# A change to a kernel

A Trainium2 kernel in raw Bass. Each change is traced through the code before it is run; then its result is given, and at the end why.

## The inputs

From the reference program:

~~~python
D_MODEL = 1024
BATCH = 1
SEQ = 1024
DEPTH = 2
CHUNK = 64
EPS = 1e-6
CONV_WIDTH = 3
CONV_DIM = D_MODEL // 2
RET_HEADS = 4
RET_HEAD_DIM = (D_MODEL // 2) // RET_HEADS
RET_DIM = RET_HEADS * RET_HEAD_DIM
ROPE_THETA = 10000.0
SB_HEADS = 8
SB_HEAD_DIM = D_MODEL // SB_HEADS
SB_DIM = SB_HEADS * SB_HEAD_DIM
SB_BLOCK = 128
FFN_MULT_OF = 256
D_FF = -(-8 * D_MODEL // (3 * FFN_MULT_OF)) * FFN_MULT_OF
EVEN_IN = 3 * CONV_DIM + 4 * RET_DIM
N_EVEN = (DEPTH + 1) // 2
N_ODD = DEPTH // 2
kernel_name = 'hybrid_conv_retention_stickbreaking_adaln_trunk'
_drawn_inputs = setup_inputs
def setup_inputs(seed: int = 0) -> dict:
    key = jax.random.key(seed)
    ks = jax.random.split(key, 17)
    def nrm(k, shape, fan_in, mult=1.0):
        return jax.random.normal(k, shape, jnp.float32) * (mult * fan_in ** -0.5)
    def gain(k, shape):
        return 1.0 + 0.02 * jax.random.normal(k, shape, jnp.float32)
    return {
        'x': jax.random.normal(ks[0], (BATCH, SEQ, D_MODEL), jnp.float32),
        'c': jax.random.normal(ks[1], (BATCH, D_MODEL), jnp.float32),
        'ada_w': nrm(ks[2], (DEPTH, D_MODEL, 6 * D_MODEL), D_MODEL, 0.5),
        'ada_b': 0.02 * jax.random.normal(ks[3], (DEPTH, 6 * D_MODEL), jnp.float32),
        'norm_mix_g': gain(ks[4], (DEPTH, D_MODEL)),
        'norm_ffn_g': gain(ks[5], (DEPTH, D_MODEL)),
        'ev_w_in': nrm(ks[6], (N_EVEN, D_MODEL, EVEN_IN), D_MODEL),
        'ev_conv_w': nrm(ks[7], (N_EVEN, CONV_WIDTH, CONV_DIM), CONV_WIDTH),
        'ev_ret_norm_g': gain(ks[8], (N_EVEN, RET_DIM)),
        'ev_w_out': nrm(ks[9], (N_EVEN, CONV_DIM + RET_DIM, D_MODEL), CONV_DIM + RET_DIM),
        'od_w_qkv': nrm(ks[10], (N_ODD, D_MODEL, 3 * SB_DIM), D_MODEL),
        'od_q_norm_g': gain(ks[11], (N_ODD, SB_HEAD_DIM)),
        'od_k_norm_g': gain(ks[12], (N_ODD, SB_HEAD_DIM)),
        'od_w_out': nrm(ks[13], (N_ODD, SB_DIM, D_MODEL), SB_DIM),
        'ffn_w_gate': nrm(ks[14], (DEPTH, D_MODEL, D_FF), D_MODEL),
        'ffn_w_up': nrm(ks[15], (DEPTH, D_MODEL, D_FF), D_MODEL),
        'ffn_w_down': nrm(ks[16], (DEPTH, D_FF, D_MODEL), D_FF),
    }
def setup_inputs(seed=0):
    import zlib
    import numpy as np
    out = dict(_drawn_inputs(seed))
    spreads = {}
    factors = {'norm_mix_g': 4.834,
     'norm_ffn_g': 25.08,
     'ev_ret_norm_g': 64.0,
     'od_q_norm_g': 200.0,
     'od_k_norm_g': 200.0,
     'od_w_qkv': 4.283,
     'od_w_out': 4.28}
    for name, (base, spread) in spreads.items():
        noise = np.random.default_rng([zlib.crc32(name.encode()), seed]).standard_normal(out[name].shape)
        drawn = base * np.exp(spread * noise) if base else spread * noise
        out[name] = __import__('jax').numpy.asarray(drawn.astype(out[name].dtype))
    for name, factor in factors.items():
        out[name] = (out[name] * factor).astype(out[name].dtype)
    return out
~~~

## The kernel

This version passes the check below. Parts that the changes do not touch are left out, as marked.

~~~python
from contextlib import ExitStack
import concourse.bass as bass
from concourse import mybir
F32 = mybir.dt.float32
F32R = mybir.dt.float32r
ALU = mybir.AluOpType
ACT = mybir.ActivationFunctionType
P = 128
T = 1024
D = 1024
KT = D // P
H = 512
NH = T // H
# ... lines 14 to 19 stand in the diff
SB_HEADS = 8
EPS = 1e-6
HEAD = 128
MOD = 6 * KT
SILU_SET = 18
LN_EXP_SET = 6
BANKS = 4
# ... lines 27 to 33 left out
ADA_PIECES = 4
# ... lines 35 to 67 left out
for _u in range(UNITS):
# ... lines 69 to 72 left out
    RET_MISC += [("stat", _u), ("ada", _u)]
# ... lines 74 to 76 left out
ZRING = 3
SRING = 3
OUT_FILL = {6: 3, 7: 3, 8: 3, 9: 3, 10: 2, 11: 2}
BEGUN = 2
PHASES = [
    ("start", 1, dict(step=8, misc=2)),
    ("norm0", 1, dict(misc=2)),
    ("conv", 2, dict(slab=6, step=12, misc=1, ada=4)),
    ("ret", 1, dict(slab=16, step=32, misc=len(RET_MISC), ada=32)),
    ("out0", 1, dict(slab=8, step=16)),
    ("norm1", 1, dict(misc=2)),
    ("ffa0", 1, dict()),
    ("ffb0", 1, dict(slab=22, step=112, misc=10, ada=40)),
    ("norm2", 1, dict(misc=2)),
    ("qkv0", 1, dict(slab=3, step=6, misc=6)),
    ("heads", 3, dict(slab=6, step=12, misc=12)),
    ("head6", 1, dict(slab=3, step=6, misc=6)),
    ("head7", 1, dict()),
    ("out1", 1, dict(slab=8, step=16)),
    ("norm3", 1, dict(misc=2)),
# ... lines 97 to 100 left out
class Counts:
    def __init__(self):
        self.base, self.per, total = {}, {}, {}
        self.bank_base, reads = {}, [0] * BANKS
        for name, iters, per in PHASES:
# ... lines 106 to 108 left out
            assert iters == 1 or steps % nb == 0
# ... lines 110 to 116 left out
def build(nc, a):
# ... lines 118 to 120 left out
    with ExitStack() as ctx:
# ... lines 122 to 126 left out
        XO, HO, WO, RO, QO, CO = 0, 32 * KB, 96 * KB, 144 * KB, 152 * KB, 200 * KB
        xT = at("xT", XO, [KT, T])
# ... lines 129 to 134 left out
        consts = at("consts", CO, [7, P])
# ... lines 136 to 140 left out
        mod = at("mod", CO + 6784, [2 * MOD])
        modA = at("modA", CO + 7168, [4, KT])
        c_e = at("c_e", CO + 7296, [KT])
        c_act = at("c_act", CO + 7328, [KT])
# ... lines 145 to 220 left out
        ada_first = [at(f"ada_first{n}", (WO + 16 * KB, HO + 48 * KB, HO + 32 * KB, WO + 32 * KB)[n], [KT, 4 * P]) for n in range(FIRST_ADA)]
        first_acc = [ada_acc, at("ada_acc1", QO + 20 * KB, [4, P])]
# ... lines 223 to 225 left out
        psG = ctx.enter_context(nc.psum_tensor("psG", [P, BANKS, H], F32))
        psZ = ctx.enter_context(nc.psum_tensor("psZ", [P, 2, H], F32))
        psO = ctx.enter_context(nc.psum_tensor("psO", [P, H], F32))
        psM = ctx.enter_context(nc.psum_tensor("psM", [P, H], F32))
# ... lines 230 to 232 left out
        x_bank = [psG[:, 3], psZ[:, 1]]
# ... lines 234 to 240 left out
        x_nat_in = [sem(f"x_nat_in{n}") for n in range(NH)]
# ... lines 242 to 246 left out
        x_turned = sem("x_turned")
        x_copied = sem("x_copied")
# ... lines 249 to 258 left out
        misc_done = sem("misc_done")
        misc_read = sem("misc_read")
        ada_first_in = [sem(f"ada_first_in{n}") for n in range(2 * FIRST_ADA)]
        ada_first_sum = sem("ada_first_sum")
# ... lines 263 to 352 left out
        first_scale = sem("first_scale")
# ... lines 354 to 362 left out
        def M(phase, i, k):
            return C.at("misc", phase, i, k)[1] + 1
# ... lines 365 to 370 left out
        def half(h):
            return slice(H * h, H * h + H)
# ... lines 373 to 376 left out
        def slab_src(phase, i, s):
# ... lines 378 to 388 left out
            first = {"qkv0": 0, "heads": 1, "head6": 7}[phase]
# ... lines 390 to 426 left out
        def first(i):
            return isinstance(i, int) and i == 0
# ... lines 429 to 497 left out
        def _(sp):
            def ada(phase, i, k):
                static, n = C.at("ada", phase, i, k)
                sp.wait_ge(ada_step, ADA_FREE + 2 * n - 2)
                sp.sem_inc(sp_turn, 1)
                g, part = divmod(k, ADA_PIECES)
                c = ada_cols_of(phase, i, g)
                l = c // MOD if phase == "ret" else 0
                rows = w["ada_w"][l][2 * P * part:2 * P * part + 2 * P, bass.ds((c - l * MOD) * P, ADA_COLS)]
                sp.dma_start(ada_raw[static % 2][:], rows.rearrange("(k p) c -> p k c", p=P)).then_inc(ada_in[static % 2], 16)
            def load_x(n):
                sp.dma_start(x_nat[:, 4 * n:4 * n + 4, :],
                             x_in[0, 4 * P * n:4 * P * n + 4 * P].rearrange("(t p) d -> p t d", p=P)).then_inc(x_nat_in[n], 16)
            def first_ada(g):
                for q in range(2):
                    rows = w["ada_w"][0][4 * P * q:4 * P * q + 4 * P]
                    sp.dma_start(ada_first[g][:, 4 * q:4 * q + 4], cols(rows, g * 4 * P, 4 * P)).then_inc(ada_first_in[2 * g + q], 16)
            load_x(0)
            first_ada(0)
            first_ada(2)
# ... lines 518 to 527 left out
            def f_spill(l, i, e):
# ... lines 529 to 531 left out
                sp.dma_start(f_dram[2 * i + f, :, :, half(h)].rearrange("q p t -> p q t"), stg.bitcast(F32)).then_inc(fs_out[e % 2], 16)
# ... lines 533 to 542 left out
            def x_again(l, h):
                sp.wait_ge(fp_done, f_prod(l, PAIRS - 1, 5 if h else 7) + 1)
                sp.wait_ge(fx_out, 48 * (l + 1))
                sp.dma_start(x_old[:, 1 - h], x_dram.rearrange("k p t -> p k t")[:, :, half(h)]).then_inc(fx_back[h], 16)
            def slab_load(phase, i, s):
                static, n = C.at("slab", phase, i, s)
                ahead = (phase, s) in (("ffb0", 1), ("ffb1", 1), ("qkv0", 0))
                sp.wait_ge(slab_ready, n + 1 + ahead)
                sp.sem_inc(sp_turn, 1)
                sp.dma_start(slab_ap(raw_of(phase, s, static)[:], phase, s), slab_src(phase, i, s)).then_inc(raw_in[static % RAW], 16)
            def o_store(hd, h):
                sp.wait_ge(o_split_lo, 2 + 2 * hd + h + 1)
                for q in range(2):
                    sp.dma_start(o_dram[q][hd, :, half(h)], s_osp[h][q][:].bitcast(F32)).then_inc(o_stored[h], 16)
            def o_fetch(h):
                sp.wait_ge(gemm_done, G("head6", 0, 5))
                sp.wait_ge(o_stored[h], ONE + 32 * (KT - 1))
                for q in range(2):
                    sp.dma_start(hT[q][:, h, 0:KT - 1].bitcast(F32), o_dram[q][0:KT - 1, :, half(h)].rearrange("k p t -> p k t")).then_inc(o_back[h], 16)
            def gate_up(l):
# ... lines 563 to 578 left out
                slab_load(f"ffb{l}", 0, 0)
                x_again(l, 1)
                slab_load(f"ffb{l}", 0, 1)
                x_again(l, 0)
                f_spill(l, i, 1)
                hid_load(l, 1)
                sp.wait_ge(fe_t12, 2 * f_later(l, i) + 2)
# ... lines 586 to 591 stand in the diff
                    for s in range(3, P_):
                        for pair in HID_BEFORE.get(s, ()):
                            hid_load(int(phase[-1]), pair)
                        slab_load(phase, 0, s)
                    continue
                def body(i):
                    for s in range(P_):
                        slab_load(phase, i, s)
                        stored = o_event(O_AFTER, phase, i, s)
                        if stored:
# ... lines 602 to 620 stand in the diff
            for t in range(4):
                out_copied(sp, 2 * t)
                out_copied(sp, 2 * t + 1)
                sp.dma_start(out[0, P * t:P * t + P, :], out_nat[t][:]).then_inc(out_done, 16)
            for e in (8, 9, 10, 11, 12, 14):
                out_copied(sp, e)
                to, got = out_part(e)
# ... lines 628 to 630 left out
        def _(pool):
# ... lines 632 to 648 left out
            for phase, iters, P_ in STREAM:
                def body(i):
                    for s in range(P_):
                        static, n = C.at("slab", phase, i, s)
                        slot, raw = slot_w(SLOT(phase, s)), raw_of(phase, s, static)
                        earlier = o_event(O_BEFORE, phase, i, s)
                        if earlier:
                            o_split(*earlier)
                        pool.wait_ge(raw_in[static % RAW], (static // RAW + 1) * 16 + i * (P_ // RAW * 16))
                        pool.wait_ge(slab_used, n + 1 + SLOTS - WINDOW[phase][s])
# ... lines 659 to 665 stand in the diff
                            pool.wait_ge(r_pv, RT * UNITS)
                        if phase == "out0" and s == 7:
                            pool.wait_ge(r_olo, UNITS)
                            for h in range(NH):
                                pool.wait_ge(ret_stored[h], 32 * (RET_HEADS - 1))
                        if phase in ("ffb0", "ffb1") and s < 2:
                            pool.wait_ge(fw_ready, f_block(int(phase[-1]), PAIRS, 0))
# ... lines 673 to 695 left out
                if phase == "heads":
                    for i in range(iters):
                        body(i)
                else:
                    loop(pool, iters, body)
        last = lambda phase: C.base[phase]["step"]
        @block.tensor
        def _(pe):
# ... lines 704 to 706 left out
            def three(o, st, mv, first, end, **kw):
                mm = nc.tensor.matmul(o, st[0], mv[0], start=first, stop=False, **kw)
                if owed:
                    mm.then_inc(slab_used, 1)
# ... lines 711 to 713 left out
            def misc(phase, i, k, mms):
                pe.wait_ge(misc_read, M(phase, i, k) - 1)
                for mm in mms:
                    got = mm()
                got.then_inc(misc_done, 1)
            def proj(phase, i, s, slab, h, src, sub=0, kts=KT, part=None, ready=None, only=None):
# ... lines 720 to 727 left out
                for k in ks:
# ... lines 729 to 731 left out
                    mm = three(psG[:, b], [q[:, k, cs] for q in wk],
                               [q[:, h, k] for q in src], k == 0, k == kts - 1)
                if ks[-1] == kts - 1:
                    mm.then_inc(gemm_done, 1)
# ... lines 736 to 744 left out
            def ada_group(phase, i):
                def one(g, mk):
                    pieces = C.at("ada", phase, i, ADA_PIECES * (g + 1))[1]
                    pe.wait_ge(ada_step, ADA_FREE + 2 * pieces)
                    misc(phase, i, mk, [lambda k=k: nc.tensor.matmul(
                        psM[:, k:k + 1], ada_acc[:, k], consts[:, 5, 0:1], start=True, stop=True)
                        for k in range(4)])
                return one
            def norm_pe(norm, h):
                g = 2 * int(norm[-1]) + h
                pe.wait_ge(n_add, KT * (g + 1))
                misc(norm, 0, norm_misc(norm, h) - norm_misc(norm, 0), [lambda: nc.tensor.matmul(psM[:], ones_mean, n_sum[:], start=True, stop=True)])
            pe.wait_ge(const_in, 16 * 9)
            misc("start", 0, 0, [lambda: nc.tensor.transpose(psM[:, 0:P], vecA_raw[:], ident)])
            misc("start", 0, 1, [lambda: nc.tensor.transpose(psM[:, 0:26], vecB_raw[0:26, :], consts[0:26, 0, 0:26])])
            def x_root_pe(h):
                pe.wait_ge(x_dg, 4 * h + 4)
# ... lines 762 to 780 stand in the diff
                        for s in slabs:
# ... lines 782 to 797 stand in the diff
            def conv(i):
                for j in range(2):
                    if i == j == 0:
                        first_conv()
                        continue
                    for h in range(NH):
                        for s in range(3):
                            proj("conv", i, 6 * j + 3 * h + s, 3 * j + s, h, hT)
                            if h == 1:
                                if (j, s) != (1, 2):
                                    used("conv", i, 6 * j + 3 + s)
                ada_group("conv", i)(0, 0)
            conv(0)
            conv(1)
# ... lines 812 to 817 left out
            def v_turn(u):
                bank_wait(pe, "ret", 0, 4 * u)
                misc("ret", 0, RET_MISC.index(("v", u)), [lambda j=j: nc.tensor.transpose(
                    psM[:, P * j:P * j + P], r_vsb[:, P * j:P * j + P], ident) for j in range(RT)])
            def k_turn(u):
                pe.wait_ge(rot, 6 * u + 6)
                misc("ret", 0, RET_MISC.index(("k", u)), [lambda j=j: nc.tensor.transpose(
                    psM[:, H - P - P * j:H - P * j], r_t[:, P * j:P * j + P], ident) for j in range(RT)])
            def state(u):
                pe.wait_ge(kn_lo, u // 2 + 1)
                pe.wait_ge(misc_read, RM("v", u))
                misc("ret", 0, RET_MISC.index(("s", u)), [lambda j=j: three(
                    psM[:, 0:P], [q[:, RT - 1 - j, :] for q in r_kn], [q[:, j, :] for q in r_v[u % 2]], j == 0, j == RT - 1)
# ... lines 831 to 840 left out
            def inter(u):
                pe.wait_ge(qd_lo, u // 2 + 1)
                pe.wait_ge(misc_read, RM("s", u - 1))
                o_free(u)
                three(psO[:], [q[:] for q in r_s], [q[:] for q in r_qd], True, False, skip_group_check=True)
            def pv(u, t):
                n = RT * u + t
                pe.wait_ge(r_wst, ONE + 3 * n + 3)
                if t == 0:
                    pe.wait_ge(misc_read, RM("v", u))
# ... lines 851 to 853 left out
                three(psO[:, P * t:], [q[:, t, :] for q in r_v[u % 2]], [wt[:, q, P * t:] for q in range(2)],
                      t == 0 and u % 2 == 0, t == RT - 1, skip_group_check=True).then_inc(r_pv, 1)
            def ret_stat(u):
                pe.wait_ge(r_ocp, 2 * u + 2)
                misc("ret", 0, RET_MISC.index(("stat", u)), [lambda: nc.tensor.matmul(
                    psM[:], ones_head, r_osq[:], start=True, stop=True)])
# ... lines 860 to 923 left out
            def out_turn(e):
# ... lines 925 to 927 left out
                for j in range(4):
                    mm = nc.tensor.transpose(end_banks[e % 4][:, P * j:P * j + P], xT[:, 4 * k4 + j, P * t:P * t + P], ident)
                mm.then_inc(end_done, 1)
            def gate_up(l):
# ... lines 932 to 954 left out
                def first_bank_free(e, m):
                    if e < 2:
                        bank_wait(pe, out_phase, 0, 12 + 2 * e + m)
                    elif e == 3:
                        if m:
                            pe.wait_ge(misc_read, norm_misc(norm, 1))
# ... lines 961 to 964 left out
                for p in range(FIRST_PRODUCTS):
# ... lines 966 to 972 left out
                    for k in range(4):
# ... lines 974 to 977 left out
                        mm = three(first_banks[2 * e + m], [block[:, q, P * k:P * k + P] for q in range(2)],
                                   [q[:, h, 4 * c + k] for q in hT], c == k == 0, c == 1 and k == 3, skip_group_check=True)
                    mm.then_inc(fp_done, 1)
                    if p == 1:
                        norm_pe(norm, 1)
                for i in range(1, PAIRS):
                    for p in range(PRODUCTS):
# ... lines 985 to 990 left out
                        for k in range(4):
                            if i == 1 and m == 0 and name in ("p6", "p7", "p5", "p4"):
                                pe.wait_ge(ft_ready[OPERAND[name]], 4 * l + k + 1)
                            mm = three(o, [block[:, q, P * k:P * k + P] for q in range(2)],
                                       [q[:, k] for q in operands[OPERAND[name]]], opens and k == 0, k == 3, skip_group_check=True)
                        mm.then_inc(fp_done, 1)
            def down(phase, next_norm=None):
# ... lines 998 to 1002 left out
                for j, pairs in enumerate(DOWN_TURNS):
                    for turn_pass in range(2):
                        h = down_half(j, turn_pass)
                        for m in range(KT):
# ... lines 1007 to 1012 left out
                            for x, pair in enumerate(pairs):
# ... lines 1014 to 1018 left out
                                for f in range(2):
                                    mm = three(psG[:, bank(phase, s)], [q[:, f, cs] for q in wk],
                                               [q[:, f, half(h)] for q in hidb[HID_OF[pair]]], x == f == 0, x == len(pairs) - 1 and f == 1)
                            mm.then_inc(gemm_done, 1)
# ... lines 1023 to 1056 left out
            def z_tile(par, hd, t):
# ... lines 1058 to 1060 left out
                if t in (0, 4):
                    pe.wait_ge(s_qk3, 6 if first(hd) and t == 0 else hd * 12 + 12)
# ... lines 1063 to 1067 left out
                mm = three(zb_[:, c0:], st, mv, True, not diag, skip_group_check=True)
                if diag:
                    mm = nc.tensor.matmul(zb_[:, c0:c0 + P], split_c[:, 0], split_c[:, 3], start=False, stop=True, skip_group_check=True)
                mm.then_inc(s_zd, 1)
            def cum_tile(hd, t):
# ... lines 1073 to 1075 left out
                for n in range(2):
                    mm = nc.tensor.matmul(zbank[t % ZRING][:, c0:], split_c[:, 1], s_s[:, t % SRING, n, c0:], start=False, stop=n == 1, skip_group_check=True)
                mm.then_inc(s_cum, 1)
            def run_tile(hd, t):
# ... lines 1080 to 1084 left out
                for n in range(2):
                    mm = nc.tensor.matmul(s_run[:, c0:], split_c[:, 2], s_s[:, t % SRING, n, c0:], start=j == 4 * h + 3 and n == 0, stop=n == 1, skip_group_check=True)
                mm.then_inc(s_ones, 1)
            def pv_tile(par, hd, t, wait_v=None):
# ... lines 1089 to 1091 left out
                if t == 0:
                    pe.wait_ge(misc_read, hd * 6 + (C.base["qkv0"]["misc"] + 6))
# ... lines 1094 to 1096 left out
                three(psO[:, c0:], [s_v[par][n][:, j, :] for n in range(2)],
                      [s_w[:, t % 2, n, c0:] for n in range(2)], j == 4 * h + 3, j == 0, skip_group_check=True).then_inc(s_pv, 1)
# ... lines 1099 to 1171 left out
        def _(act):
            act.dma_start(consts[:], a["consts"]).then_inc(const_in, 16)
# ... lines 1174 to 1187 left out
            def fn(o, i_, f, **kw):
                return nc.scalar.activation(o, i_, f, **kw)
            def load_set(n):
                nc.scalar.add_instruction(mybir.InstLoadActFuncSet(name=nc.get_next_instruction_name(), act_func_set_id=n))
            def norm_hi(norm, h, k):
                l, which = divmod(int(norm[-1]), 2)
                e = KT * (2 * l + h) + k
                sh = mod[:, l * MOD + 3 * KT * which + k:l * MOD + 3 * KT * which + k + 1]
                if which:
                    act.wait_ge(fn_ht, 16 * l + KT * h + k + 1)
                    fn(hT[0][:, h, k], xT[:, k, half(h)], ACT.Identity, bias=sh).then_inc(fn_hi, 1)
# ... lines 1199 to 1201 left out
            def norm_squares(norm, h, x_wait, tiles_after=lambda m: ()):
                g = 2 * int(norm[-1]) + h
                for k in range(KT):
# ... lines 1205 to 1207 left out
                    fn(n_sq[k % 2][:], xT[:, k, half(h)], ACT.Square).then_inc(n_sqd, 1)
                    for tile in tiles_after(k):
                        norm_hi(norm, 0, tile)
            def norm_root(norm, h):
                g = 2 * int(norm[-1]) + h
                act.wait_ge(misc_done, norm_misc(norm, h))
# ... lines 1214 to 1216 left out
                fn(n_r[:], psM[:], ACT.Ln, bias=EPS).then_inc(n_rs, 1)
                act.wait_ge(n_rs, 2 * g + 1)
                fn(n_r[:], n_r[:], ACT.Exp, scale=-0.5).then_inc(n_rs, 1)
# ... lines 1220 to 1228 left out
            act.wait_ge(misc_done, 1)
            fn(vecA[:], psM[:, 0:P], ACT.Copy).then_inc(misc_read, 1)
            act.wait_ge(misc_done, 2)
            fn(vecB[:], psM[:, 0:26], ACT.Copy).then_inc(misc_read, 1)
            act.wait_ge(misc_read, 2)
            fn(c_e[:], vecB[:, B_C:B_C + KT], ACT.Exp, scale=-1.0).then_inc(c_steps, 1)
            def x_squares(h):
                act.wait_ge(x_nat_in[h], 16)
# ... lines 1237 to 1240 left out
            def x_column_root(h):
                c = slice(4 * h, 4 * h + 4)
                act.wait_ge(x_sq, 4 * h + 4)
                fn(x_col[1][:, c], x_col[0][:, c], ACT.Ln, scale=1.0 / D, bias=EPS).then_inc(x_rs, 1)
                act.wait_ge(x_rs, 2 * h + 1)
                fn(x_col[1][:, c], x_col[1][:, c], ACT.Exp, scale=-0.5).then_inc(x_rs, 1)
            def x_diagonal(h):
                act.wait_ge(x_newt, 5 * h + 5)
                for j in range(4):
                    fn(x_diag[h][:, j], ident, ACT.Copy, scale=x_col[1][:, 4 * h + j:4 * h + j + 1]).then_inc(x_dg, 1)
            x_squares(0)
            x_column_root(0)
            for k in range(KT):
# ... lines 1254 to 1264 stand in the diff
            def spill(norm, wait):
                wait()
                act.dma_start(x_dram.rearrange("k p t -> p k t"), xT[:]).then_inc(x_out, 16)
            for k in range(4, KT):
                norm_hi("norm0", 0, k)
            spill("norm0", lambda: act.wait_ge(x_copied, KT))
            def conv_copy(i, j, h):
                s = 6 * j + 3 * h
                act.wait_ge(gemm_done, G("conv", i, s))
                fn(csb[h][:], psG[:, bank("conv", s)], ACT.Copy).then_inc(bank_read[bank("conv", s)], 1)
            for k in range(KT):
                norm_hi("norm0", 1, k)
                if k == 1:
                    conv_copy(0, 0, 0)
            def conv(i):
                for j in range(2):
                    for h in range(NH):
# ... lines 1282 to 1285 left out
                        act.dma_start(m_dram[0][f, :, half(h)], ob_sp[h][0][:].bitcast(F32)).then_inc(conv_stored[h], 16)
                        act.wait_ge(ob_lo, 2 * f + h + 1)
                        act.dma_start(m_dram[1][f, :, half(h)], ob_sp[h][1][:].bitcast(F32)).then_inc(conv_stored[h], 16)
# ... lines 1289 to 1291 left out
            conv(0)
# ... lines 1293 to 1295 left out
            conv(1)
            def qk_high(u, m):
                act.wait_ge(rot, 3 * (2 * u + m) + 3)
                fn((r_q, r_k)[m][u % 2][0][:], r_t[:], ACT.Copy).then_inc(qk_hi, 1)
            def v_copy(u):
                act.wait_ge(gemm_done, G("ret", 0, 4 * u))
                fn(r_vsb[:], psG[:, bank("ret", 4 * u)], ACT.Copy).then_inc(bank_read[bank("ret", 4 * u)], 1)
            def v_high(u):
                act.wait_ge(misc_done, RM("v", u))
                if u >= 2:
                    act.wait_ge(r_pv, RT * (u - 1))
                fn(r_v[u % 2][0][:], psM[:].rearrange("p (j c) -> p j c", c=P), ACT.Copy).then_inc(r_vhi, 1)
# ... lines 1308 to 1310 left out
            def out_high(u):
                i, h = divmod(u, NH)
                act.wait_ge(r_on, 2 * u + 2)
                if u < UNITS - 2:
                    if u:
                        act.wait_ge(ret_stored[1 - h], 32 * ((u + 1) // 2))
                    fn(r_oh[:], r_o32[:], ACT.Copy).then_inc(r_ohi, 1)
                    act.wait_ge(r_ohi, u + 1)
                    act.dma_start(m_dram[0][4 + i, :, half(h)], r_oh[:].bitcast(F32)).then_inc(ret_stored[h], 16)
                else:
                    fn(hT[0][:, h, KT - 1], r_o32[:], ACT.Copy).then_inc(r_ohi, 1)
            def out_low_store(u):
                i, h = divmod(u, NH)
                act.wait_ge(r_olo, u + 1)
                act.dma_start(m_dram[1][4 + i, :, half(h)], r_ol[:].bitcast(F32)).then_inc(ret_stored[h], 16)
            def m_reload(h):
                act.wait_ge(conv_stored[h], 32 * 4)
                act.wait_ge(ret_stored[h], 32 * (RET_HEADS - 1))
                for q in range(2):
                    act.dma_start(hT[q][:, h, 0:KT - 1].bitcast(F32), m_dram[q][0:KT - 1, :, half(h)].rearrange("k p t -> p k t")).then_inc(m_back[h], 16)
            def x_reload(m):
                act.dma_start(xT[:, m:m + 4], x_dram[m:m + 4].rearrange("k p t -> p k t")).then_inc(x_back[m // 4], 16)
            def ret_phase(u):
# ... lines 1334 to 1345 left out
                if h == 0:
                    act.wait_ge(misc_read, RM("k", u))
                    fn(r_kn[0][:], r_u[:].rearrange("p (j c) -> p j c", c=P), ACT.Copy).then_inc(kn_hi, 1)
# ... lines 1349 to 1352 left out
                if h == 0:
                    act.wait_ge(misc_done, RM("s", u))
                    fn(r_s[0][:], psM[:, 0:P], ACT.Copy).then_inc(rs_hi, 1)
# ... lines 1356 to 1360 left out
                fn(r_osb[:], psO[:], ACT.Copy).then_inc(r_ocp, 1)
# ... lines 1362 to 1365 left out
                act.wait_ge(misc_done, RM("stat", u))
                fn(r_r[:], psM[:], ACT.Ln, bias=EPS).then_inc(misc_read, 1)
                act.wait_ge(misc_read, RM("stat", u))
                fn(r_r[:], r_r[:], ACT.Exp, scale=-0.5).then_inc(r_rs, 1)
                if h == 0:
                    act.wait_ge(qd_mul, i + 1)
                    fn(r_qd[0][:], r_u[:], ACT.Copy).then_inc(qd_hi, 1)
# ... lines 1373 to 1385 left out
            def gate_up(l, x_wait):
                norm = f"norm{2 * l + 1}"
                def x_spill(h, ks):
                    act.dma_start(x_dram.rearrange("k p t -> p k t")[:, ks, half(h)], xT[:, ks, half(h)]).then_inc(fx_out, 16)
                def w_high(loc):
# ... lines 1391 to 1398 left out
                    fn(f_w[:, loc % WRING, 0], f_source(i, b), ACT.Copy).then_inc(fw_hi, 1)
                def first_copy(i, m):
# ... lines 1401 to 1404 left out
                    fn(f_p1[:, m], psG[:, m], ACT.Copy).then_inc(fe_p1, 1)
# ... lines 1406 to 1412 left out
                def hid_high(i, e):
# ... lines 1414 to 1418 left out
                    fn(f_stg[e % 2][0], f_hid[e % 2], ACT.Copy).then_inc(fe_hi, 1)
# ... lines 1420 to 1427 left out
                def first_high(e):
# ... lines 1429 to 1432 left out
                    fn(first_stg[:, 0], first_hid, ACT.Copy).then_inc(fe_hi, 1)
                def t_high(name, k):
# ... lines 1435 to 1440 left out
                    fn(hi, src, ACT.Copy).then_inc(ft_hi, 1)
# ... lines 1442 to 1523 left out
            def qkv_first(phase, i, off, e, head):
# ... lines 1525 to 1528 left out
                if m < 2:
# ... lines 1530 to 1535 left out
                    fn(raw[:], psG[:, bank(phase, s)], ACT.Copy).then_inc(bank_read[bank(phase, s)], 1)
                    bank_wait(act, phase, i, s)
                    fn(sq[:], raw[:], ACT.Square).then_inc(s_raw_cp, 1)
                else:
                    if phase != "qkv0":
                        act.wait_ge(misc_done, M(phase, i, s) - 1)
                    elif h:
                        act.wait_ge(misc_done, M(phase, i, e - 3))
                    fn(s_vsb[:], psG[:, bank(phase, s)], ACT.Copy).then_inc(bank_read[bank(phase, s)], 1)
            def qkv_second(phase, i, off, e, par, head):
                hd = head[0] + i * head[1]
                act.wait_ge(misc_done, M(phase, i, 2 * off + e))
                m, h, n = qkv_step(phase, e)
                if m < 2:
                    root = s_r[qk_pair(phase, n)]
                    fn(root[:], psM[:], ACT.Ln, bias=EPS).then_inc(misc_read, 1)
                    act.wait_ge(misc_read, M(phase, i, 2 * off + e))
                    fn(root[:], root[:], ACT.Exp, scale=-0.5).then_inc(s_rs, 1)
                else:
                    fn(s_v[par][0][:, 4 * h:4 * h + 4, :], psM[:].rearrange("p (j c) -> p j c", c=P), ACT.Copy).then_inc(s_vhi, 1)
            def soft(hd, t):
# ... lines 1557 to 1564 left out
                fn(buf, buf, ACT.Exp, scale=-1.0).then_inc(s_act, 1)
# ... lines 1566 to 1580 left out
            def copy_out(hd, hd_static, h):
                act.wait_ge(s_pv, hd * NT + (WPAR + (4 if h == 0 else NT)))
                act.wait_ge(o_split_lo, hd * 2 + (h + 1))
                fn(s_osb[:, h], psO[:], ACT.Copy).then_inc(s_o_copied, 1)
# ... lines 1585 to 1642 left out
            for e in (0, 1, 2, 3, 4, 5, 6, 7, 8, 9, 10, 11, 13, 15):
                to, got = out_part(e)
                act.wait_ge(end_done, e + 1)
                fn(got, end_banks[e % 4], ACT.Copy).then_inc(end_read[e % 4], 1)
# ... lines 1647 to 1650 left out
        def _(dve):
# ... lines 1652 to 1658 left out
            def split(o, i_, hi_sem, hi_n, lo_sem, add=None):
# ... lines 1660 to 1662 left out
            def ada(phase, i, k):
                static, n = C.at("ada", phase, i, k)
                dve.wait_ge(ada_in[static % 2], (static // 2 + 1) * 16 + i * (C.per[phase]["ada"] // 2 * 16))
                acc = ada_acc[:].rearrange("p k c -> p (k c)")
                for half_ in range(2):
                    kt = 2 * (k % ADA_PIECES) + half_
                    src, cc = ada_raw[static % 2][:, half_], c_act[:, kt:kt + 1]
                    if kt:
                        dve.wait_ge(ada_step, ADA_FREE + 2 * n + half_)
                        V.scalar_tensor_tensor(acc, src, cc, acc, ALU.mult, ALU.add).then_inc(ada_step, 1)
                    else:
                        V.tensor_scalar(acc, src, cc, None, ALU.mult).then_inc(ada_step, 1)
            def ada_cols(phase, i, mk, c):
                dve.wait_ge(misc_done, M(phase, i, mk))
                at_ = bass.ds(c, 4)
                V.tensor_tensor(mod[:, at_], psM[:, 0:4], vecA[:, at_], ALU.add).then_inc(misc_read, 1)
            def mod_gain(l, which, n):
                sc = mod[:, l * MOD + KT * (3 * which + 1):l * MOD + KT * (3 * which + 2)]
                gain = vecA[:, V_NORM + 16 * which + KT * l:V_NORM + 16 * which + KT * l + KT]
                V.scalar_tensor_tensor(modA[:, 2 * l + which], sc, 1.0, gain, ALU.add, ALU.mult).then_inc(gain_ready, 1)
                dve.wait_ge(gain_ready, n)
            class Norm:
                def __init__(self, norm):
                    self.norm, self.q = norm, int(norm[-1])
                def add(self, h, k):
# ... lines 1688 to 1691 left out
                    else:
                        dve.wait_ge(n_add, KT * g + k)
                        V.tensor_tensor(n_sum[:], n_sum[:], n_sq[k % 2][:], ALU.add).then_inc(n_add, 1)
                def newton(self, h):
# ... lines 1696 to 1698 left out
                    V.scalar_tensor_tensor(nt[:], psM[:], EPS, n_r[:], ALU.add, ALU.mult).then_inc(misc_read, 1)
                    dve.wait_ge(misc_read, norm_misc(self.norm, h))
                    V.scalar_tensor_tensor(nt[:], nt[:], -0.5, n_r[:], ALU.mult, ALU.mult).then_inc(n_newt, 1)
                    dve.wait_ge(n_newt, 2 * g + 1)
                    V.scalar_tensor_tensor(n_r[:], nt[:], 1.5, n_r[:], ALU.add, ALU.mult).then_inc(n_newt, 1)
                    dve.wait_ge(n_newt, 2 * g + 2)
                def low(self, h, k):
                    l, which = divmod(self.q, 2)
                    e = KT * (2 * l + h) + k
                    sh = mod[:, l * MOD + 3 * KT * which + k:l * MOD + 3 * KT * which + k + 1]
                    hi, lo = hT[0][:, h, k], hT[1][:, h, k]
                    if which:
                        dve.wait_ge(fn_hi, 16 * l + KT * h + k + 1)
                        V.scalar_tensor_tensor(lo, xT[:, k, half(h)], sh, hi.bitcast(F32), ALU.add, ALU.subtract).then_inc(fb22_ready if h else fb_ready, 1)
                        return
                    dve.wait_ge(n_hi, e + 1)
                    V.scalar_tensor_tensor(lo, n_t[k % 2][:], sh, hi.bitcast(F32), ALU.add, ALU.subtract).then_inc(h_ready, 1)
                def h_tile(self, h, k, low=True):
# ... lines 1717 to 1719 left out
                    if which:
                        x = xT[:, k, half(h)]
# ... lines 1722 to 1730 left out
                    V.scalar_tensor_tensor(n_t[k % 2][:], xT[:, k, half(h)], modA[:, 2 * l + which, k:k + 1], root, ALU.mult, ALU.mult).then_inc(n_ht, 1)
# ... lines 1732 to 1735 left out
                def after(self, h, m, plan):
                    adds, tiles_ = plan
                    for k in adds:
                        self.add(*k)
# ... lines 1740 to 1744 left out
            V.tensor_copy(split_c[:, 0:3], consts[:, 0:3]).then_inc(c_split, 1)
            V.tensor_copy(split_c[:, 3], consts[:, 6]).then_inc(c_split, 1)
            V.memset(zb[:, 0:2], 0.0).then_inc(c_split, 1)
            dve.wait_ge(c_steps, 1)
            V.tensor_scalar(c_e[:], c_e[:], 1.0, None, ALU.add).then_inc(c_steps, 1)
            dve.wait_ge(c_steps, 2)
            V.reciprocal(c_e[:], c_e[:]).then_inc(c_steps, 1)
            dve.wait_ge(c_steps, 3)
            V.tensor_tensor(c_act[:], c_e[:], vecB[:, B_C:B_C + KT], ALU.mult).then_inc(c_steps, 1)
            V.tensor_scalar(qg[:, 0:1], vecB[:, B_Q:B_Q + 1], HEAD ** -0.5, None, ALU.mult).then_inc(c_steps, 1)
            dve.wait_ge(c_steps, 5)
            norm0 = Norm("norm0")
            dve.sem_inc(n_add, 2 * KT)
            dve.sem_inc(n_newt, 2 * NH)
# ... lines 1759 to 1764 stand in the diff
                        dve.wait_ge(ada_first_sum, KT * n + kt)
                        V.scalar_tensor_tensor(acc, src, cc, acc, ALU.mult, ALU.add).then_inc(ada_first_sum, 1)
                    else:
                        V.tensor_scalar(acc, src, cc, None, ALU.mult).then_inc(ada_first_sum, 1)
            def x_newton(h):
                c = slice(4 * h, 4 * h + 4)
                r, v, t = x_col[1][:, c], x_col[2][:, c], x_col[3][:, c]
                dve.wait_ge(x_rs, 2 * h + 2)
                V.tensor_scalar(v, x_col[0][:, c], 1.0 / D, EPS, ALU.mult, ALU.add).then_inc(x_newt, 1)
                dve.wait_ge(x_newt, 5 * h + 1)
                V.tensor_tensor(t, v, r, ALU.mult).then_inc(x_newt, 1)
                dve.wait_ge(x_newt, 5 * h + 2)
                V.tensor_tensor(t, t, r, ALU.mult).then_inc(x_newt, 1)
                dve.wait_ge(x_newt, 5 * h + 3)
                V.tensor_scalar(t, t, -0.5, 1.5, ALU.mult, ALU.add).then_inc(x_newt, 1)
                dve.wait_ge(x_newt, 5 * h + 4)
                V.tensor_tensor(r, r, t, ALU.mult).then_inc(x_newt, 1)
            def first_mod(n):
                c = 4 * n
                dve.wait_ge(misc_done, M("norm0", 0, n))
                V.tensor_tensor(mod[:, KT + c:KT + c + 4], psM[:, 8 + c:12 + c], vecA[:, KT + c:KT + c + 4], ALU.add).then_inc(first_scale, 1)
                V.tensor_tensor(mod[:, c:c + 4], psM[:, c:c + 4], vecA[:, c:c + 4], ALU.add).then_inc(misc_read, 1)
                dve.wait_ge(first_scale, n + 1)
                V.scalar_tensor_tensor(modA[:, 0, c:c + 4], mod[:, KT + c:KT + c + 4], 1.0, vecA[:, V_NORM + c:V_NORM + c + 4],
                                       ALU.add, ALU.mult).then_inc(gain_ready, 1)
                dve.wait_ge(gain_ready, n + 1)
                dve.wait_ge(misc_read, M("norm0", 0, n))
            def conv_z(i, j, h):
                s = 6 * j + 3 * h + 1
                dve.wait_ge(gemm_done, G("conv", i, s))
                bank_wait(dve, "conv", i, s - 1)
                if h == 0:
                    dve.wait_ge(tap, ONE + 6 * j + 3 * h + 12 * i)
                z = zb[:, 2 + H * h:2 + H * h + H]
                V.tensor_tensor(z, csb[h][:], psG[:, bank("conv", s)], ALU.mult).then_inc(bank_read[bank("conv", s)], 1)
            first_sum(0, 0)
            x_newton(0)
            first_sum(0, 1)
            first_sum(1, 0)
            first_sum(1, 1)
            first_mod(0)
            for b in range(BANKS):
                dve.wait_ge(bank_read[b], 2)
            dve.wait_ge(x_root_in, 1)
# ... lines 1809 to 1826 stand in the diff
                    f = j + 2 * i
                    tapw = lambda n: vecB[:, bass.ds(B_CONV + 4 * n + j + 2 * i, 1)]
                    for h in range(NH):
                        n0 = ONE + 6 * j + 3 * h + 12 * i
                        if h == 1:
                            ada("conv", i, 2 * j + 1)
                        s = 6 * j + 3 * h + 1
# ... lines 1834 to 1836 left out
                        bank_wait(dve, "conv", i, s)
                        y = yb[h][:]
                        dve.wait_ge(bank_read[bank("conv", s - 5)], uses("conv", i, s - 5) + 1)
                        V.tensor_scalar(y, z, tapw(2), None, ALU.mult).then_inc(tap, 1)
                        dve.wait_ge(tap, n0 + 1)
                        V.scalar_tensor_tensor(y, zb[:, 1 + H * h:1 + H * h + H], tapw(1), y, ALU.mult, ALU.add).then_inc(tap, 1)
                        dve.wait_ge(tap, n0 + 2)
                        V.scalar_tensor_tensor(y, zb[:, H * h:H * h + H], tapw(0), y, ALU.mult, ALU.add).then_inc(tap, 1)
                        if h == 0:
                            ada("conv", i, 2 * j)
                        s = 6 * j + 3 * h + 2
                        dve.wait_ge(gemm_done, G("conv", i, s))
# ... lines 1849 to 1853 left out
                        V.tensor_tensor(ob[h][:], yb[h][:], psG[:, bank("conv", s)], ALU.mult).then_inc(bank_read[bank("conv", s)], 1)
                        bank_wait(dve, "conv", i, s)
# ... lines 1856 to 1858 left out
                ada_cols("conv", i, 0, ada_cols_of("conv", i, 0))
            conv(0)
            conv(1)
            dve.wait_ge(trig_in, 16)
            def rotate(u, m):
                h, r = u % 2, 2 * u + m
                b = bank("ret", 4 * u + 1 + m)
                ps, cs, sn = psG[:, b], trig[:, 0, half(h)], trig[:, 1, half(h)]
# ... lines 1867 to 1877 left out
                V.tensor_tensor(r_t[:], r_t[:], r_u[:], ALU.add).then_inc(rot, 1)
# ... lines 1879 to 1889 left out
            def k_decayed(u):
                dve.wait_ge(k_dec_done, u // 2 + 1)
                dve.wait_ge(misc_done, RM("k", u))
                V.tensor_tensor(r_u[:].rearrange("p (j c) -> p j c", c=P), psM[:].rearrange("p (j c) -> p j c", c=P),
                                k_dec[:].unsqueeze(2).to_broadcast((P, RT, P)), ALU.mult).then_inc(misc_read, 1)
# ... lines 1895 to 1897 left out
            def state_low(u):
                dve.wait_ge(rs_hi, u // 2 + 1)
                V.tensor_tensor(r_s[1][:], psM[:, 0:P], r_s[0][:].bitcast(F32), ALU.subtract).then_inc(misc_read, 1)
            def v_low(u):
                dve.wait_ge(r_vhi, u + 1)
                V.tensor_tensor(r_v[u % 2][1][:], psM[:].rearrange("p (j c) -> p j c", c=P), r_v[u % 2][0][:].bitcast(F32), ALU.subtract).then_inc(misc_read, 1)
# ... lines 1904 to 1970 left out
            def out_step(phase, s):
# ... lines 1972 to 1978 left out
                V.scalar_tensor_tensor(xT[:, m, half(h)], psG[:, b], mod[:, g1:g1 + 1], xT[:, m, half(h)], ALU.mult, ALU.add).then_inc(bank_read[b], 1)
# ... lines 1980 to 2007 left out
            def out_dve(phase, norm, begun=0):
# ... lines 2009 to 2043 left out
                def first_hidden(e):
# ... lines 2045 to 2049 left out
                    V.tensor_tensor(first_hid, first_sil, (psG[:, 1], psG[:, 3], psZ[:, 1], psM[:])[e], ALU.mult).then_inc(fe_hid, 1)
# ... lines 2051 to 2099 left out
            def first_y(l, i, m):
                dve.wait_ge(fp_done, f_prod(l, i, f_at("p6") + m) + 1)
                dve.wait_ge(fe_p1, 2 * f_later(l, i) + m + 1)
                V.tensor_tensor(f_y[m], f_p1[:, m], psG[:, 2 + m], ALU.add).then_inc(fe_y1, 1)
            def gate_up_dve(l):
# ... lines 2105 to 2117 left out
                def second_y(i, m):
                    dve.wait_ge(fp_done, f_prod(l, i, f_at("p5") + m) + 1)
                    V.tensor_tensor(f_y[2 + m], f_p1[:, m], psG[:, 2 + m], ALU.add).then_inc(fe_y2, 1)
# ... lines 2121 to 2319 left out
def shape_constants():
# ... lines 2321 to 2323 left out
    consts = np.zeros((P, 7, P), f)
# ... lines 2325 to 2352 left out
~~~

## The check

Each version is built for the chip and then run in the instruction-level simulator with its race detector on. The run must end, and the outputs must be finite and agree with the reference within bounds. A version can fail by a data race, a semaphore race, a deadlock, NaN or inf, wrong values, a read of memory that it has not written, or a refusal by the build. The simulator fills memory that was never written with NaN and refuses most reads of bytes that still belong to an earlier tile.

## Change 1, to the kernel above

~~~diff
--- before.py
+++ after.py
@@ -14,6 +14,7 @@
 D_FF = 2816
 FIRST_ADA = 4
 FIRST_ORDER = (0, 2, 1, 3)
+FIRST_SUMS = 3 * KT + KT // 2
 PAIRS = D_FF // P // 2
 CONV = 512
 RET_HEADS = 4
@@ -586,6 +587,19 @@
                 slab_load(f"ffb{l}", 0, 2)
                 f_spill(l, i, 2)
                 f_spill(l, i, 3)
+            slab_load("conv", 0, 0)
+            load_x(1)
+            slab_load("conv", 0, 1)
+            first_ada(1)
+            slab_load("conv", 0, 2)
+            first_ada(3)
+            slab_load("conv", 0, 3)
+            ada("conv", 0, 0)
+            ada("conv", 0, 1)
+            slab_load("conv", 0, 4)
+            slab_load("conv", 0, 5)
+            ada("conv", 0, 2)
+            ada("conv", 0, 3)
             for phase, iters, P_ in STREAM:
                 if phase in ("ffb0", "ffb1"):
                     gate_up(int(phase[-1]))
@@ -602,19 +616,10 @@
                             o_store(*stored)
                         if phase == "out1" and s in (3, 4):
                             o_fetch(s - 3)
-                        if phase == "conv" and first(i) and s < 2:
-                            if s == 1:
-                                load_x(1)
-                            continue
-                        if phase == "conv" and first(i) and s == 2:
-                            first_ada(1)
-                            first_ada(3)
-                            ada("conv", 0, 0)
-                            ada("conv", 0, 1)
                         for k in ADA_AFTER.get(phase, {}).get(s, ()):
                             ada("ret" if phase == "out0" else phase, i, k)
                 if phase in ("conv", "heads"):
-                    for i in range(iters):
+                    for i in range(phase == "conv", iters):
                         body(i)
                 else:
                     loop(sp, iters, body)
@@ -659,7 +664,8 @@
                         if phase == "conv" and s == 2:
                             pool.wait_ge(ada_first_sum, KT)
                         if phase == "conv" and s == 4:
-                            pool.wait_ge(ada_first_sum, KT * FIRST_ADA)
+                            pool.wait_ge(ada_first_sum, FIRST_SUMS)
+                            pool.wait_ge(misc_done, M("norm0", 0, 1))
                         if phase == "out0" and s == 4:
                             pool.wait_ge(r_z, RT * UNITS)
                         if phase == "out0" and s == 5:
@@ -762,19 +768,29 @@
                 for j in range(4):
                     mm = nc.tensor.matmul(x_root[h][:, P * j:P * j + P], consts[:, 5], x_diag[h][:, j], start=True, stop=True)
                 mm.then_inc(x_root_in, 1)
-            def first_cols(n):
-                pe.wait_ge(ada_first_sum, 2 * KT * (n + 1))
-                misc("norm0", 0, n, [lambda k=k, q=q: nc.tensor.matmul(
-                    psM[:, 4 * n + 8 * q + k:4 * n + 8 * q + k + 1], first_acc[q][:, k], consts[:, 5, 0:1], start=True, stop=True)
-                    for q in range(2) for k in range(4)])
+            def first_cols(n, q, begun=False):
+                pe.wait_ge(ada_first_sum, min(KT * (2 * n + q + 1), FIRST_SUMS))
+                for k in range(4):
+                    mm = nc.tensor.matmul(psM[:, 4 * n + 8 * q + k:4 * n + 8 * q + k + 1], first_acc[q][:, k], consts[:, 5, 0:1],
+                                          start=not begun, stop=True, skip_group_check=True)
+                if q:
+                    mm.then_inc(misc_done, 1)
+            def first_direct():
+                pe.wait_ge(ada_first_in[7], 16)
+                for k in range(4):
+                    for kt in range(4, KT):
+                        nc.tensor.matmul(psM[:, 12 + k:13 + k], ada_first[3][:, kt, P * k:P * k + P], c_act[:, kt:kt + 1],
+                                         start=kt == 4, stop=False, skip_group_check=True)
             pe.wait_ge(x_nat_in[0], 16)
             for s in range(KT):
                 pe.wait_ge(bank_read[s % BANKS], s // BANKS)
                 for j in range(4):
                     mm = nc.tensor.transpose(psG[:, s % BANKS, P * j:P * j + P], x_nat[:, j, P * s:P * s + P], ident)
                 mm.then_inc(gemm_done, 1)
+            pe.wait_ge(misc_read, M("norm0", 0, 0) - 1)
+            first_cols(0, 0)
             x_root_pe(0)
-            first_cols(0)
+            first_cols(0, 1)
             def first_conv():
                 def k_major(h, slabs, ks):
                     for k in ks:
@@ -782,16 +798,27 @@
                             proj("conv", 0, 3 * h + s, s, h, hT, only=(k,), ready=h_wait("norm0", h) if s == slabs[0] else None)
                             if h == 1 and k == KT - 1:
                                 used("conv", 0, 3 + s)
-                k_major(0, (0, 1), range(4))
-                pe.wait_ge(x_nat_in[1], 16)
-                for k in range(KT):
+                def x_turn(k):
                     if k >= 2:
                         pe.wait_ge(x_copied, k - 1)
                     for j in range(4):
                         mm = nc.tensor.transpose(x_bank[k % 2][:, P * j:P * j + P], x_nat[:, 4 + j, P * k:P * k + P], ident)
                     mm.then_inc(x_turned, 1)
+                pe.wait_ge(x_nat_in[1], 16)
+                x_turn(0)
+                x_turn(1)
+                for k in range(4):
+                    k_major(0, (0,), (k,))
+                    x_turn(k + 2)
+                k_major(0, (1,), (0, 1))
+                x_turn(6)
+                k_major(0, (1,), (2, 3))
+                x_turn(7)
+                pe.wait_ge(misc_read, M("norm0", 0, 1) - 1)
+                first_direct()
                 k_major(0, (2,), range(4))
-                first_cols(1)
+                first_cols(1, 0)
+                first_cols(1, 1, True)
                 x_root_pe(1)
                 k_major(0, (0, 1, 2), range(4, KT))
                 k_major(1, (0, 1, 2), range(KT))
@@ -1254,11 +1281,14 @@
                 act.wait_ge(gemm_done, k + 1)
                 fn(xT[:, k, half(0)], psG[:, k % BANKS], ACT.Copy).then_inc(bank_read[k % BANKS], 1)
             x_diagonal(0)
+            def x_copy(k):
+                act.wait_ge(x_turned, k + 1)
+                fn(xT[:, k, half(1)], x_bank[k % 2], ACT.Copy).then_inc(x_copied, 1)
             for k in range(4):
                 norm_hi("norm0", 0, k)
-            for k in range(KT):
-                act.wait_ge(x_turned, k + 1)
-                fn(xT[:, k, half(1)], x_bank[k % 2], ACT.Copy).then_inc(x_copied, 1)
+                x_copy(k)
+            for k in range(4, KT):
+                x_copy(k)
             x_squares(1)
             x_column_root(1)
             x_diagonal(1)
@@ -1759,6 +1789,8 @@
             def first_sum(n, q):
                 g, acc = FIRST_ORDER[n], first_acc[n % 2][:].rearrange("p k c -> p (k c)")
                 dve.wait_ge(ada_first_in[2 * g + q], 16)
+                if n >= 2:
+                    dve.wait_ge(misc_done, M("norm0", 0, 0))
                 for kt in range(4 * q, 4 * q + 4):
                     src, cc = ada_first[g][:, kt], c_act[:, kt:kt + 1]
                     if kt:
@@ -1809,18 +1841,19 @@
             for k in range(4):
                 norm0.h_tile(0, k)
             norm0.low(0, 3)
-            for n in (2, 3):
-                for q in range(2):
-                    first_sum(n, q)
-            x_newton(1)
+            first_sum(2, 0)
+            first_sum(2, 1)
+            first_sum(3, 0)
             first_mod(1)
             for k in range(4, KT):
                 norm0.h_tile(0, k, k > 4)
+                if k == 5:
+                    x_newton(1)
             dve.wait_ge(x_copied, KT)
             dve.wait_ge(x_root_in, 2)
             for k in range(KT):
                 norm0.h_tile(1, k)
-                if k == 1:
+                if k == 2:
                     conv_z(0, 0, 0)
             def conv(i):
                 for j in range(2):
~~~

### Trace

1. The hunks in order:
 - `FIRST_SUMS = 3*KT + KT//2` = 28.
 - SP: conv iteration 0 is unrolled into six slab loads, `load_x(1)`, `first_ada(1)`, `first_ada(3)` and ada 0..3. The old special cases go, and the loop for conv starts at 1.
 - Pool: slab 4 waits for `ada_first_sum` 28 (was 32) and `misc_done` M("norm0",0,1).
 - PE: `first_cols` is split by q and writes psM columns 4n+8q+k. `first_direct` is new and writes psM columns 12..15 from `ada_first[3]`, kt 4..7. Turns are interleaved with products (`x_turned`, `x_copied`, psG bank 3, psZ[1]).
 - ACT: `x_copy(k)` alternates with `norm_hi`.
 - DVE: `first_sum` gets a `misc_done` wait, `first_sum(3,1)` is dropped, and `x_newton(1)` and `conv_z(0,0,0)` move.

2. SP coverage. Conv has slab=6 and ada=4 per iteration. The unrolled list has slabs 0..5 and ada 0..3, and `range(1, 2)` supplies i=1, so nothing is loaded twice or missed. Does ada 2 block something? It waits for `ada_step >= ADA_FREE + 2`, which is DVE piece 0 in `conv(0)`. That needs j=0 products on slabs 0..2, all issued earlier. `first_ada(1)` follows slab 1 and `first_ada(3)` follows slab 2, whose load depends at most on early conversions. No cycle shows in these lines; the `slab_ready` starting value is left out.

3. Pool at slab 4. The start phase has two misc items, so M("norm0",0,0)=3 and M("norm0",0,1)=4. `misc_done` 4 comes from `first_cols(1, 1, True)`. Does PE need slab 4 before that? It has used only slabs 0, 1 and 2 by then (`k_major(0, (2,), range(4))`). Slabs 3.. belong to j=1. No deadlock. The new wait also protects the PE reads of `ada_first[3]` at WO+32 KB, since PE matmuls complete in order and the increment sits on a later matmul.

4. DVE counts. `first_sum(0..2)` gives 24 increments, and `first_sum(3,0)` waits 24+kt for kt 1..3 and ends at 28. PE waits are min(8(2n+q+1), 28): 8, 16, 24, 28. All are reachable. Accumulator reuse: `first_sum(2,0)` overwrites `ada_acc` after `misc_done` 3, whose increment follows the reads by both `first_cols(0,·)` calls. `ada_acc1` is covered by the same value.

5. Turns. `x_turn(0)` and `x_turn(1)` need no copy. `x_turn(2)` waits for `x_copied` 1, i.e. ACT `x_copy(0)`, which follows `norm_hi` of tile 0. `x_turn(5)` waits 4, from `x_copy(3)`. `x_turn(6)` and `x_turn(7)` wait 5 and 6, from ACT's second loop. PE's product k needs tile k from ACT and DVE. ACT's tile k needs at most turn k-1, already issued by PE. The chain advances. Slab 0 partial sums sit in bank 0 and slab 1 in bank 1, while the turns use psG 3 and psZ 1, so a turn's start does not touch a product's bank.

6. `x_newton(1)` after tile 5 waits for `x_rs` 4. ACT reaches `x_column_root(1)` after `x_copy(7)`, which needs `x_turn(7)`; PE's next step toward it needs only tiles 0..3. ACT needs no high tile 4 before that point, because `norm_hi` 4..7 comes after `x_diagonal(1)`. Does DVE's tile 5 block on it? `h_tile(0, 4)` and `h_tile(0, 5)` write n_t[0] and n_t[1], last used by tiles 2 and 3, and `k > 4` makes tile 5 ask for a low. That low would be of tile 4 if `h_tile` lags by one, as the separate `norm0.low(0, 3)` suggests, and `low` waits for `n_hi` of tile 4. ACT's tile-4 high follows `x_diagonal(1)`, which waits `x_newt` 10 from `x_newton(1)`. That could be a cycle.

7. Checking step 6: `for k in range(4, KT): norm_hi("norm0", 0, k)` does stand after `x_diagonal(1)`. The call `h_tile(0, k, k > 4)` has its body in lines 1717 to 1735, left out. With low(3) done explicitly and k=4 passing False, k=5 passes True, so a low of tile k-1 = 4 inside that call is plausible. It could be placed before or after the new product. In either case it would precede `if k == 5: x_newton(1)`, and its wait `n_hi >= 5` needs ACT past `x_diagonal(1)`. Is another step between? ACT's printed sequence is `x_squares(1)`, `x_column_root(1)`, `x_diagonal(1)`, then `def spill` and `norm_hi` 4..7. The hunk's context ends at `x_diagonal(1)` inside lines 1254 to 1264 and its tail, and the next printed lines are `def spill` and the loop. So the order is as read, but the decisive lag is in unseen lines. `after` and `h_tile` are not fully printed, so a deadlock stays possible, not established.

8. PSUM bits in psM. `first_direct` runs, for k=0..3, kt=4 with start and kt 5..7 without. Are columns 12..15 still marked when `first_cols(1, 1, True)` adds with `start=not begun` = False? The Trainium skill's PSUM page says that a start matmul clears the written bits of the whole 2 KiB bank on the quadrants it writes, not only its columns. The stationary tile has 128 columns, so all four quadrants are covered. k=1's start clears column 12's bit, k=2's clears 13's, k=3's clears 14's. Then `first_cols(1, 0)` issues four starts on columns 4..7 of the same bank and clears 15's too.

9. Does the passing code agree with that reading? `run_tile` starts only at j == 4h+3 on `s_run[:, c0:]`, then widens with start False; with j=4h+3 on the last block, the wider columns are right for later heads only if start cleared bits beyond its own columns. That agrees.

10. Result of `first_cols(1, 1, True)`: all four columns have clear bits, so each matmul overwrites. The kt 4..7 contribution is lost, and `skip_group_check=True` silences the group check. `first_mod(1)` then adds psM[:, 12:16] to `vecA`, giving scales for tiles 4..7 of norm0 from only half the 1024 rows. With ada_w at 0.5·fan_in^-0.5 the missing part is roughly 0.2 per channel against 1+scale, on 512 channels: finite and large.

11. `first_direct` operands: F32 `ada_first[3]` and `c_act` in SBUF. `c_act` is ordered through earlier `ada_first_sum` waits, and the data by `ada_first_in[7] >= 16`. psM was released by `misc_read` 3. Legal and ordered.

12. Weighing: the lost partial sum is certain on every schedule that reaches it. The cycle of steps 6 and 7 would stop the run first, but rests on an unseen lag in `h_tile`. No race was found. The forecast is wrong values, with deadlock as the main alternative.

Verdict before the run: it gives wrong values (chance of passing: 4 in 100).

### Result

The version deadlocked.

~~~text
DeadlockException: Deadlock detected!
simulate(): machine quiescent with 59 timeline(s) still parked — deadlock:
  core 0 I-14860: parked on SemWait { wait: SyncWait { sync_type: semaphore, id: 107, ant_name: Some("x_newt"), wait_mode: sem_ge_imm, wait_value: Some(10), wait_reg: None }, receive_overhead_ns: 8 }
  core 0 I-18500: parked on SemWait { wait: SyncWait { sync_type: semaphore, id: 145, ant_name: Some("n_hi"), wait_mode: sem_ge_imm, wait_value: Some(5), wait_reg: None }, receive_overhead_ns: 7 }
[cut]
~~~

## Trying a fix

Steps 6 and 7: `x_newt` 10 is the parked diagonal wait, `n_hi` 5 likely the low of tile 4 asked for before `x_newton(1)`. Newton must follow tile 4, which asks for no low. Step 10's lost sum, hidden behind this, needs one start for psM's shared bank.

~~~diff
--- before.py
+++ after.py
@@ -781,5 +781,5 @@
                     for kt in range(4, KT):
                         nc.tensor.matmul(psM[:, 12 + k:13 + k], ada_first[3][:, kt, P * k:P * k + P], c_act[:, kt:kt + 1],
-                                         start=kt == 4, stop=False, skip_group_check=True)
+                                         start=k == 0 and kt == 4, stop=False, skip_group_check=True)
             pe.wait_ge(x_nat_in[0], 16)
             for s in range(KT):
@@ -818,5 +818,5 @@
                 first_direct()
                 k_major(0, (2,), range(4))
-                first_cols(1, 0)
+                first_cols(1, 0, True)
                 first_cols(1, 1, True)
                 x_root_pe(1)
@@ -1848,5 +1848,5 @@
             for k in range(4, KT):
                 norm0.h_tile(0, k, k > 4)
-                if k == 5:
+                if k == 4:
                     x_newton(1)
             dve.wait_ge(x_copied, KT)
~~~

After tile 4 `x_newton(1)` needs only `x_rs` 4, which ACT reaches before its tile-4 high, so the cycle opens. The single start clears the whole bank's bits; columns 4..7 are then overwritten and columns 12..15 keep kt 4..7 and gain the rest. No count moves. The main risk is a race that the deadlock hid, around the earlier turns into psG bank 3, or an unseen wait inside `h_tile`; both look less likely than a pass. Chance of passing: 80 in 100.

The patched version passed the check.

The run confirms that the cycle is gone and the values agree; the patched version was not run on a chip. The psM hunks ran only together with the move, so no run proves them alone. "Newton must follow tile 4" is too strong: it has to precede tile 5's call, and before `first_mod(1)` would also do. The patch cures the fault; it gives up only `x_newton(1)`'s place behind tile 5.

## Why change 1 failed

Each engine runs its program in order, so a wait may not stand ahead of an increment that its own producer needs. The rule comes from program order and semaphore counts; the same circular wait would hang a chip (not run). Here the call for tile 5 waits for `n_hi` 5, which ACT gives only after `x_diagonal(1)`. That waits for `x_newt` 10, which `x_newton(1)` gives only after that call. Before the change `x_newton(1)` stood ahead of all later tiles.

For psM, a start clears the whole bank's bits on the quadrants it writes, so a sum left open there allows no later start on those quadrants until it closes.

The trace in hindsight. Steps 6 and 7 built exactly this cycle, with the right values 5 and 10. Step 7 then called it "possible, not established", and step 12 ranked it below the PSUM fault although it "would stop the run first".

The lag was decidable from print. `norm0.low(0, 3)` follows four calls of `h_tile`, and of the calls for tiles 0 to 7 only tile 4's passes False. If a call made its own tile's low half, tile 3 would be done twice and tile 4 never. So call k makes low k-1. The body of `h_tile` is not printed, but the parked `n_hi` 5 is the count that `low` waits for on tile 4, which bears this out.

The PSUM finding of steps 8 and 10 stands by the Trainium skill's page on PSUM. The deadlock message does not show it, and no run had that fault without the cycle. The patched version mends both and passes.

Step 9's support was weak, since the lines that set `c0` in `run_tile` are not printed.

To carry over. When a change moves a block of waits and increments into a software-pipelined loop, work out which tile each call's delayed half belongs to. Then check, for that half and for every other wait that now stands ahead of the moved block, that its producer can meet it without an increment that the block still owes.
